# A change to a kernel

A Trainium2 kernel in raw Bass. Each change is traced through the code before it is run; then its result is given, and at the end why.

## The inputs

From the reference program:

~~~python
D_MODEL = 1024
BATCH = 1
SEQ = 1024
DEPTH = 1
HEAD_DIM = 64
N_HEADS_DIL = D_MODEL // (2 * HEAD_DIM)
N_HEADS_NA = D_MODEL // (2 * HEAD_DIM)
WIDTH_DIL = N_HEADS_DIL * HEAD_DIM
WIDTH_NA = N_HEADS_NA * HEAD_DIM
MIX_WIDTH = WIDTH_DIL + WIDTH_NA
DIL_PATTERNS = ((128, 1), (512, 4), (2048, 16))
DIL_BLOCK = 64
GRID_W = 64
NA_WIN_ROWS = 8
NA_WIN_COLS = 16
NA_Q_ROWS = 4
NA_Q_COLS = 16
NA_K_COLS = 32
N_GROUPS = 4
EXPERTS_PER_GROUP = 4
N_EXPERTS = N_GROUPS * EXPERTS_PER_GROUP
TOP_K_EXPERT = 2
D_EXPERT = 256
RMS_EPS = 1e-6
NEG_INF = -1e30
D_MIX = D_MODEL
EPS = 1e-6
GLA_HEADS = 4
GLA_DV_TOTAL = D_MIX // 2
GLA_DK_TOTAL = GLA_DV_TOTAL // 2
GLA_DK = GLA_DK_TOTAL // GLA_HEADS
GLA_DV = GLA_DV_TOTAL // GLA_HEADS
GLA_LOW_RANK = 16
GLA_GATE_NORM = 16.0
GLA_CHUNK = 64
S5_WIDTH = D_MIX // 4
S5_GROUP = 16
S5_GROUPS = S5_WIDTH // S5_GROUP
S5_STATE = 64
S5_DT_MIN = 1e-3
S5_DT_MAX = 1e-1
RG_WIDTH = D_MIX // 4
RG_HEADS = 4
RG_HEAD_DIM = RG_WIDTH // RG_HEADS
def setup_inputs(seed=0):
    out = dict(first_inputs(seed))
    for name, value in second_inputs(seed + 1).items():
        if name != "x":
            out[name + "_2"] = value
    return out
def setup_inputs(seed=0):
    import zlib
    import numpy as np
    out = dict(_drawn_inputs(seed))
    spreads = {}
    factors = {'b_group': 5.342,
     'b_router': 3.451,
     's5_lambda_re_2': 200.0,
     's5_lambda_im_2': 34.92,
     's5_log_dt_2': 30.344,
     's5_c_re_2': 21.416,
     's5_b_re_2': 8.0,
     's5_b_im_2': 8.0,
     's5_c_im_2': 8.0}
    for name, (base, spread) in spreads.items():
        noise = np.random.default_rng([zlib.crc32(name.encode()), seed]).standard_normal(out[name].shape)
        drawn = base * np.exp(spread * noise) if base else spread * noise
        out[name] = __import__('jax').numpy.asarray(drawn.astype(out[name].dtype))
    for name, factor in factors.items():
        out[name] = (out[name] * factor).astype(out[name].dtype)
    return out
~~~

## The kernel

This version passes the check below. Parts that the changes do not touch are left out, as marked.

~~~python
import concourse.bass as bass
from concourse import mybir
from contextlib import ExitStack
import numpy as np
P = 128
S = 1024
D = 1024
NT = D // P
HALF = 512
DH = 64
NH = 16
# ... lines 12 to 18 stand in the diff
F_EXP = 256
NBLK = 2 * S // P + N_EXP - 1
XPG = 6
XBUF = 3
FF = 22
CH = 64
# ... lines 25 to 37 left out
    _at += _n
NCOL = _at
def key_tiles(h, i):
# ... lines 41 to 47 stand in the diff
    y_slots = nc.dram_tensor("y_slots", (NBLK * P, D), f32, kind="Internal").ap()
    ctx = ExitStack()
    with ctx:
        def sb(name, shape, dt=f32):
            return ctx.enter_context(nc.sbuf_tensor(name, shape, dt))
        def sem(name):
# ... lines 54 to 61 stand in the diff
        sp4 = sb("sp4", [P, 2])
        epsc = sb("epsc", [P, 1])
        negm = sb("negm", [P, 4])
# ... lines 65 to 67 left out
        PS = [ctx.enter_context(nc.psum_tensor(f"ps{i}", [P, S], f32)) for i in range(SLOTS)]
        def par(name, c=0, n=1):
            return cst[:, PCOLS[name] + c:PCOLS[name] + c + n]
        def mat(name, c=0, n=P):
            return cst[:, MCOLS[name] + c:MCOLS[name] + c + n]
        ones, ident = mat("ones"), mat("ident")
        mix_ones = ones
        w_loaded = [sem(f"w_loaded{i}") for i in range(RING)]
        mm_done = sem("mm_done")
# ... lines 77 to 80 left out
        s5_loaded = sem("s5_loaded")
# ... lines 82 to 89 left out
        xT_ready, up_ready, hT_ready, y_ready, ysum_ready = (
            sem("xT_ready"), sem("up_ready"), sem("hT_ready"), sem("y_ready"), sem("ysum_ready"))
        ysum_added = sem("ysum_added")
        out_stored = sem("out_stored")
        sq_ready, sq_used, std_ready, normed = sem("sq_ready"), sem("sq_used"), sem("std_ready"), sem("normed")
        eps_set = sem("eps_set")
        qkv_ready = sem("qkv_ready")
        scores_ready, exp_done, probs_ready, pT_ready, heads_done = (
            sem("scores_ready"), sem("exp_done"), sem("probs_ready"), sem("pT_ready"), sem("heads_done"))
        h_ready = sem("h_ready")
        gdiff_ready, gexp_done, tdiff_ready, texp_done = (
# ... lines 101 to 106 stand in the diff
            sem("s5b_ready"), sem("s5bT_ready"), sem("s5x_ready"), sem("s5y_ready"), sem("s5g_ready"), sem("s5s_ready"), sem("s5_ready"))
        s5in_ready, gk_biased, gexps_used, decay_ready, gk_abs, gk_exp, gk_ln, bc_ready, gexps, gprods, klT_ready, state_ready, intra_ready, o_ready, gsilu, gla_ready = (
            sem(n) for n in ("s5in_ready", "gk_biased", "gexps_used", "decay_ready", "gk_abs", "gk_exp", "gk_ln", "bc_ready", "gexps", "gprods", "klT_ready", "state_ready",
                             "intra_ready", "o_ready", "gsilu", "gla_ready"))
        conv0_ready, conv1_ready, gelu_ready, ffact_ready = (
            sem("conv0_ready"), sem("conv1_ready"), sem("gelu_ready"), sem("ffact_ready"))
        dve_link, act_link = sem("dve_link"), sem("act_link")
        final_ready = sem("final_ready")
# ... lines 115 to 117 left out
        U_IN, U_OUT, U_IN2 = 0, 24, 32
# ... lines 119 to 122 left out
        def take(k):
            at[0] += k
            return at[0] - k
        norms = []
        sq_base = [0]
        emptied = {}
        def done(n):
            return n + 1 - sum(c["use"] < n for c in norms)
        def add_norm(src, gain, dst, scratch, tiles, use):
            norms.append(dict(src=src, gain=gain, dst=dst, scratch=scratch, tiles=tiles, use=use, sq0=sq_base[0],
                              index=len(norms)))
            sq_base[0] += tiles
            emptied[use] = (std_ready, len(norms))
# ... lines 136 to 142 stand in the diff
        NU = NH * NT
        use_s, use_t, use_o = {}, {}, {}
        for t in range(NU + LAG_O):
# ... lines 146 to 153 left out
        P_OUT = take(8)
        n_ffn = add_norm(Hp, "norm_ffn", Bp, Wp[10:13], 8, take(1))
# ... lines 156 to 159 left out
        for t in range(NBLK + 2):
            for lag, of in ((0, use_x), (1, use_g), (2, use_y), (1, use_h)):
                if 0 <= t - lag < NBLK:
                    of[t - lag] = take(1)
# ... lines 164 to 175 stand in the diff
        P_KV = take(8)
        P_SC = take(4)
        P_O = []
# ... lines 179 to 191 left out
        emptied[P_ROUTE], emptied[P_RANK] = (gdiff_ready, 1), (rank_read, 1)
# ... lines 193 to 195 left out
        for m in range(8):
            emptied[P_OUT + m] = (h_ready, m + 1)
            emptied[P_XTM + m] = (xtm_ready, m + 1)
            emptied[P_YSUM + m] = (ysum_ready, m + 1)
# ... lines 200 to 228 stand in the diff
              "w2": (368, 8), "t4": (376, 32), "v4b": (408, 32), "c4": (440, 32), "tm": (472, 8), "gs": (480, 8),
              "t5": (488, 32), "nblk": (520, 16), "ends": (536, 16), "start": (552, 16), "fe": (568, NBLK), "fq": (600, NBLK),
# ... lines 231 to 245 left out
        @block.sync
        def _(sp):
# ... lines 248 to 255 stand in the diff
                        sp.wait_ge(blocks_done, sp.value_load(R("ends_i")[0:1, e - XBUF:e - XBUF + 1].bitcast(i32), min_val=1, max_val=NBLK + 1))
                    sp.dma_start(xw[:, (e % XBUF) * XPG * S:(e % XBUF + 1) * XPG * S], w_moe[e]).then_inc(expert_dma[e % XBUF], 16)
                    if e >= 1:
                        sp.wait_ge(expert_dma[(e - 1) % XBUF], 16 * ((e - 1) // XBUF + 1))
                        sp.sem_inc(expert_loaded, 1)
                sp.wait_ge(expert_dma[(N_EXP - 1) % XBUF], 16 * ((N_EXP - 1) // XBUF + 1))
                sp.sem_inc(expert_loaded, 1)
            for i in range(4):
                sp.dma_start(hT[:, 2 * i:2 * i + 2, :], xT[:, 2 * i:2 * i + 2, :]).then_inc(x_loaded[i], 16)
# ... lines 265 to 276 left out
            for t in range(NT):
                sp.wait_ge(final_ready, t + 1)
                sp.dma_start(out[:, t, :], hT[:, t, :]).then_inc(out_stored, 16)
            sp.wait_ge(out_stored, 16 * NT)
        STRIPS = [hT[:, 0:2, :].rearrange("p a b -> p (a b)")[:, 0:STRIP],
                  hT[:, 2:4, :].rearrange("p a b -> p (a b)")[:, 0:STRIP]]
        SB = [hT[:, 4, :], hT[:, 5, :], W[:, 24, :]]
        PT = [hT[:, 6, :], hT[:, 7, :]]
        @block.gpsimd
# ... lines 286 to 292 stand in the diff
                    pool.dma_start(STRIPS[h % 2], dil_strip[h]).then_inc(strip_loaded[h % 2], 16)
                else:
                    pool.dma_start(STRIPS[h % 2][:, 0:NF + NI], na_strip[h - 8]).then_inc(strip_loaded[h % 2], 16)
            pool.wait_ge(heads_done, NU)
            pool.dma_start(hT[:], xT).then_inc(x_again, 16)
# ... lines 298 to 311 left out
            pool.wait_ge(mm_done, done(use_y[NBLK - 1]))
            for tt in range(NT):
                for r, name in enumerate(("p1i", "p2i")):
                    k = (2 * tt + r) % 4
                    if tt >= 2:
# ... lines 317 to 325 stand in the diff
                if n >= SLOTS:
                    pe.wait_ge(*emptied[n - SLOTS])
                return PS[n % SLOTS]
            def unit(u):
                pe.wait_ge(w_loaded[u % RING], 16 * (u // RING + 1))
                return ring[:, u % RING, :]
            def column_tile(u, n, rhs, kt=NT):
                ps, w = slot(n), unit(u)
                for half in range(2):
                    for k in range(kt):
                        mm = pe.matmul(ps[:, half * HALF:(half + 1) * HALF], w[:, k * P:(k + 1) * P],
# ... lines 337 to 354 stand in the diff
                    pe.wait_ge(sq_ready, c["sq0"] + t + 1)
                    for half in range(2):
                        mm = pe.matmul(ps[:, half * HALF:(half + 1) * HALF], ones,
                                       c["scratch"][t % 2][:, half * HALF:(half + 1) * HALF],
                                       start=(t == 0), stop=(t == c["tiles"] - 1))
                    mm.then_inc(sq_used, 1)
            pe.wait_ge(cst_loaded, 16)
            norm(n_mix)
# ... lines 363 to 380 stand in the diff
                pe.wait_ge(probs_ready, u + 1)
                ps = slot(use_t[u])
                for j in range(k1 - k0):
                    mm = pe.transpose(ps[:, j * P:(j + 1) * P], SB[u % 3][:, j * P:(j + 1) * P], ident)
                mm.then_inc(mm_done, 1)
            def mix(u):
                h = u // NT
                k0, k1 = key_tiles(h, u % NT)
# ... lines 389 to 459 left out
            for tt in range(NT):
                pe.wait_ge(ysum_added, tt + 1)
                ps = slot(P_YSUM + tt)
                for k in range(NT):
                    mm = pe.transpose(ps[:, k * P:(k + 1) * P], YG[(2 * tt + 1) % 4][:, k * P:(k + 1) * P], ident)
                mm.then_inc(mm_done, 1)
# ... lines 466 to 521 stand in the diff
                for half in range(2):
                    for k in range(2):
# ... lines 524 to 535 stand in the diff
                ps = slot(P_KLT + m)
                for tt in range(NT):
                    mm = pe.transpose(ps[:, tt * P:(tt + 1) * P], Wp[PG_K + m][:, tt * P:(tt + 1) * P], ident)
                mm.then_inc(mm_done, 1)
            vv = W[:, PG_V:PG_V + 4, :].rearrange("p a (b c) -> p (a b) c", c=HALF)
            for m in range(2):
                pe.wait_ge(klT_ready, m + 1)
                for q4 in range(4):
                    ps = slot(P_KV + 4 * m + q4)
                    for j in range(4):
                        n = 4 * q4 + j
                        r0, tt = (n % 2) * CH, n // 2
# ... lines 548 to 597 left out
        def _(act):
            links = [0]
            def link(ins):
                links[0] += 1
                ins.then_inc(act_link, 1)
                act.wait_ge(act_link, links[0])
            def norm(c, gate=None):
                for t in range(c["tiles"]):
                    if gate is not None:
                        gate(t)
                    if c["sq0"] + t >= 2:
                        act.wait_ge(sq_used, c["sq0"] + t - 1)
                    act.activation(c["scratch"][t % 2], c["src"][t], ACT.Square).then_inc(sq_ready, 1)
                act.wait_ge(sq_used, c["sq0"] + c["tiles"])
                if c["index"]:
                    act.wait_ge(normed, c["index"])
                act.activation(c["scratch"][2], PS[c["use"] % SLOTS][:, :], ACT.Sqrt, bias=epsc[:],
                               scale=1.0 / (P * c["tiles"])).then_inc(std_ready, 1)
# ... lines 616 to 620 left out
            act.wait_ge(normed, 1)
            for m in range(24):
                n = U_QKV + m
                act.wait_ge(mm_done, done(n))
                ps = PS[n % SLOTS]
# ... lines 626 to 634 stand in the diff
                act.wait_ge(scores_ready, u + 1)
                s = SB[u % 3][:, 0:(k1 - k0) * P]
                act.activation(s, s, ACT.Exp, bias=negm[:, u % 4:u % 4 + 1], scale=-1.0,
                               accum_out=den[:, u % 4:u % 4 + 1]).then_inc(exp_done, 1)
            def copy_pT(u):
                k0, k1 = key_tiles(u // NT, u % NT)
                n = use_t[u]
                act.wait_ge(mm_done, done(n))
# ... lines 643 to 684 left out
            def moe_gate(t):
                act.wait_ge(ysum_ready, NT)
            norm(n_fin1, moe_gate)
            def fin1_gate(t):
                act.wait_ge(normed, n_fin1["index"] + 1)
            norm(n_att2, fin1_gate)
# ... lines 691 to 734 stand in the diff
            act.wait_ge(gk_abs, 2)
            link(act.activation(pair(2), pair(2), ACT.Exp, scale=-1.0))
            act.activation(pair(2), pair(2), ACT.Ln, bias=1.0).then_inc(gk_ln, 1)
# ... lines 738 to 777 left out
        def _(dve):
            links = [0]
            def link(ins):
                links[0] += 1
                ins.then_inc(dve_link, 1)
                dve.wait_ge(dve_link, links[0])
            def norm(c, last=None):
                r = c["scratch"][2]
                dve.wait_ge(std_ready, c["index"] + 1)
                link(dve.reciprocal(r, r))
                for t in range(c["tiles"]):
                    g = par(c["gain"], t + (4 if c is n_na else 0))
                    ins = dve.scalar_tensor_tensor(out=c["dst"][t], in0=c["src"][t], scalar=g, in1=r,
                                                   op0=ALU.mult, op1=ALU.mult)
                    if last is not None:
                        ins.then_inc(last, 1)
                if last is None:
                    ins.then_inc(normed, 1)
                    dve.wait_ge(normed, c["index"] + 1)
# ... lines 797 to 1068 left out
            for tt in range(NT):
# ... lines 1070 to 1076 left out
                dve.wait_ge(mm_done, done(P_YSUM + tt))
                cols = hT[:, :, tt * P:(tt + 1) * P]
                dve.tensor_tensor(cols, PS[(P_YSUM + tt) % SLOTS][:, :].rearrange("p (k n) -> p k n", n=P), cols,
# ... lines 1080 to 1088 stand in the diff
                                                   in1=y[:, s_:S], op0=ALU.mult, op1=ALU.add)
                    if s_ < 3:
                        link(ins)
# ... lines 1092 to 1183 stand in the diff
                n = P_GK + m
                dve.wait_ge(mm_done, done(n))
                x = PS[n % SLOTS][:, :]
                dve.tensor_scalar(Wp[m], x, par("gk_bias", m), None, ALU.add).then_inc(gk_biased, 1)
# ... lines 1188 to 1274 left out
    count = ((ad <= 64).astype(int) + ((d % 4 == 0) & (ad <= 256)) + (d % 16 == 0))
# ... lines 1276 to 1289 left out
    return np.ascontiguousarray(np.concatenate([full, inner], axis=2))
# ... lines 1291 to 1293 left out
def pack(i):
# ... lines 1295 to 1299 left out
    def put(name, a, cols=PCOLS):
# ... lines 1301 to 1312 left out
    put("s5_d", tiles(i["s5_d_2"][0]))
# ... lines 1314 to 1317 left out
    put("rg_ba", tiles(i["rg_b_a_2"][0]))
    put("rg_bx", tiles(i["rg_b_x_2"][0]))
    put("rg_lam", tiles(i["rg_lambda_2"][0]))
    put("rg_norm", tiles(i["rg_norm_2"][0]))
# ... lines 1322 to 1333 left out
    rg = np.zeros((P, 4, P), f)
# ... lines 1335 to 1346 left out
    cols = {"dil": [w[:, 512 * n:512 * (n + 1)] for n in range(3)], "na": [w[:, 1536 + 512 * n:1536 + 512 * (n + 1)] for n in range(3)]}
    w_in = column_units(np.concatenate([cols["dil"][0], cols["na"][0], cols["dil"][1], cols["na"][1], cols["dil"][2], cols["na"][2]], 1))
    gate, up = (np.asarray(i[n][0]).reshape(N_EXP, NT, P, F_EXP) for n in ("w_gate", "w_up"))
# ... lines 1350 to 1352 left out
    w_in2 = column_units(np.concatenate([w2[:, 1808:2064], w2[:, 2064:2320], w2[:, 1552:1808], w2[:, 0:512], w2[:, 1024:1536], w2[:, 512:1024]], 1))
    up_u = column_units(i["w_up_2"][0])
# ... lines 1355 to 1373 stand in the diff
    from concourse.bass_utils import run_bass_kernel_spmd
    nc = bacc.Bacc("TRN2", target_bir_lowering=False, num_devices=1)
    arrays = pack({k: np.asarray(v) for k, v in inputs.items()})
    args = [nc.dram_tensor(k, a.shape, mybir.dt.from_np(a.dtype), kind="ExternalInput").ap() for k, a in arrays.items()]
    args.append(nc.dram_tensor("outT", (P, NT, S), mybir.dt.float32, kind="ExternalOutput").ap())
# ... lines 1379 to 1382 left out
~~~

## The check

Each version is built for the chip and then run in the instruction-level simulator with its race detector on. The run must end, and the outputs must be finite and agree with the reference within bounds. A version can fail by a data race, a semaphore race, a deadlock, NaN or inf, wrong values, a read of memory that it has not written, or a refusal by the build. The simulator fills memory that was never written with NaN and refuses most reads of bytes that still belong to an earlier tile.

## Change 1, to the kernel above

~~~diff
--- before.py
+++ after.py
@@ -12,7 +12,7 @@
 NEG = -1e30
 EPS = 1e-6
 SLOTS = 4
-RING = 8
+RING = 4
 STRIP = 1920
 NF, NI = 7 * P, 5 * P
 N_EXP, N_GRP, EPG = 16, 4, 4
@@ -41,7 +41,7 @@
     if h < 8:
         return 0, 8
     return (max(i - 2, 0), min(i + 3, 8)) if 2 <= i <= 5 else ((0, 4) if i < 2 else (4, 8))
-def build(nc, xT, params, w_in, w_out, w_moe, w_in2, w_out2, w_up, w_down, dil_strip, na_strip, s5_mats, out):
+def build(nc, xT, params, w_in, w_out, w_moe, w_in2, w_out2, w_up, w_down, dil_strip, na_strip, s5_b, s5_c, out):
     f32, i32, u32 = mybir.dt.float32, mybir.dt.int32, mybir.dt.uint32
     ALU, ACT, AX = mybir.AluOpType, mybir.ActivationFunctionType, mybir.AxisListType
     x_slots = nc.dram_tensor("x_slots", (NBLK * P, D), f32, kind="Internal").ap()
@@ -54,8 +54,8 @@
             return ctx.enter_context(nc.semaphore(name))
         hT = sb("hT", [P, NT, S])
         ring = sb("ring", [P, RING, NT * P])
-        W = sb("work", [P, 33, S])
-        bT = W[:, 25:33, :]
+        W = sb("work", [P, 37, S])
+        bT = W[:, 29:37, :]
         cst = sb("cst", [P, NCOL])
         small = sb("small", [P, 40, 8])
         s5p = sb("s5p", [P, 26, 8])
@@ -101,6 +101,7 @@
             sem("gdiff_ready"), sem("gexp_done"), sem("tdiff_ready"), sem("texp_done"))
         silu_ready = sem("silu_ready")
         in2_ready = sem("in2_ready")
+        qz_ready, onep_ready, s5v_ready, pool_link, s5c_ready = (sem(n) for n in ("qz_ready", "onep_ready", "s5v_ready", "pool_link", "s5c_ready"))
         conv_ready, gates_ready, tanh_ready, root_ready, ggate_ready, rg_ready = (
             sem("conv_ready"), sem("gates_ready"), sem("tanh_ready"), sem("root_ready"), sem("ggate_ready"), sem("rg_ready"))
         s5b_ready, s5bT_ready, s5x_ready, s5y_ready, s5g_ready, s5s_ready, s5_ready = (
@@ -136,7 +137,7 @@
             return norms[-1]
         Hp = [hT[:, t, :] for t in range(NT)]
         Bp = [bT[:, t, :] for t in range(NT)]
-        Wp = [W[:, t, :] for t in range(25)]
+        Wp = [W[:, t, :] for t in range(29)]
         n_mix = add_norm(Hp, "norm_mix", Bp, Wp[22:25], 8, take(1))
         U_QKV = take(24)
         LAG_T, LAG_O = 2, 3
@@ -164,12 +165,23 @@
         P_YSUM = take(8)
         n_fin1 = add_norm(Hp, "norm_final", Hp, Wp[22:25], 8, take(1))
         n_att2 = add_norm(Hp, "attn_norm", Bp, Wp[22:25], 8, take(1))
-        P_IN2 = take(19)
-        P_RG = take(4)
-        n_rg = add_norm(Wp[2:4], "rg_norm", Bp[6:8], [Wp[4], Wp[5], Wp[19]], 2, take(1))
+        MAIN = [take(1) for _ in range(6)]
         P_S5T = take(2)
-        P_S5 = take(24)
+        P_RG, P_BU, P_CX = [], [], []
+        for c in range(2):
+            P_RG += [take(1), take(1)]
+            MAIN += [take(1)] if c == 0 else [take(1) for _ in range(3)]
+        for j in range(9):
+            if j < 8:
+                P_BU.append(take(2))
+            if j < 4:
+                MAIN.append(take(1))
+            if j >= 1:
+                P_CX.append(take(1))
+        MAIN += [take(1), take(1)]
         P_GLU = take(2)
+        MAIN += [take(1) for _ in range(3)]
+        n_rg = add_norm(Wp[2:4], "rg_norm", Bp[6:8], [Wp[19], Wp[20], Wp[23]], 2, take(1))
         n_s5 = add_norm(Wp[0:2], "s5_norm", Bp[4:6], [Wp[19], Wp[20], Wp[21]], 2, take(1))
         P_GK = take(2)
         P_KLT = take(2)
@@ -200,29 +212,34 @@
             emptied[P_OUT2 + m] = (h_ready, 8 + m + 1)
             emptied[P_DOWN + m] = (h_ready, 16 + m + 1)
             emptied[P_KV + m] = (state_ready, m + 1)
-            emptied[P_S5 + 3 * m] = emptied[P_S5 + 3 * m + 1] = (s5in_ready, m + 1)
-            emptied[P_S5 + 3 * m + 2] = (s5y_ready, m + 1)
+            emptied[P_BU[m]] = emptied[P_BU[m] + 1] = (s5in_ready, m + 1)
+            emptied[P_CX[m]] = (s5y_ready, m + 1)
         for m in range(19):
-            emptied[P_IN2 + m] = (in2_ready, m + 1)
+            emptied[MAIN[m]] = (in2_ready, m + 1)
         for m in range(2):
             emptied[P_S5T + m] = (s5bT_ready, m + 1)
             emptied[P_GLU + m] = (s5s_ready, m + 1)
             emptied[P_GK + m] = (gk_biased, m + 1)
             emptied[P_KLT + m] = (klT_ready, m + 1)
         for m in range(4):
-            emptied[P_RG + m] = (gates_ready, m + 1)
+            emptied[P_RG[m]] = (gates_ready, m + 1)
             emptied[P_SC + m] = (intra_ready, m + 1)
             emptied[P_O[m]] = (o_ready, m + 1)
         for j in range(FF):
             emptied[P_UP + 2 * j] = (conv1_ready, j + 1)
             emptied[P_UP + 2 * j + 1] = (ffact_ready, j + 1)
-        unit_use = [U_QKV + m for m in range(16)] + [U_QKV + 19] * 4 + [U_QKV + 23] * 4 + [P_OUT + m for m in range(8)]
-        unit_use += [P_IN2 + m for m in range(14)] + [P_IN2 + 18] * 4
+        unit_use = [U_QKV + m for m in range(24)] + [P_OUT + m for m in range(8)]
+        unit_use += MAIN[0:18]
         unit_use += [P_OUT2 + m for m in range(8)] + [P_UP + j for j in range(2 * FF)] + [P_DOWN + j // 3 for j in range(24)]
-        Mp = [Wp[0], Wp[1], Wp[18], Wp[22]]
-        PG_U, PG_RX, PG_RG, PG_Q, PG_K, PG_V, PG_G, PG_LOW = 0, 2, 4, 6, 8, 10, 14, 18
+        Mp = Wp[25:29]
+        PG_U, PG_RX, PG_RG, PG_Q, PG_K, PG_V, PG_G = 0, 2, 4, 6, 8, 10, 14
         def pair(p0):
             return W[:, p0:p0 + 2, :]
+        EC, ES, TA, TB = [Wp[19], Wp[21]], [Wp[20], Wp[22]], Wp[23], Wp[24]
+        VR, VI, QA, QB = [Wp[25], Wp[10]], [Wp[26], Wp[11]], Wp[12], Wp[13]
+        BT, YS = [Wp[27], Wp[28]], [Wp[4], Wp[5]]
+        cmat = Wp[18][:, 0:512].rearrange("p (c j n) -> p c j n", c=2, j=8)
+        QZ = [Wp[25], Wp[26]]
         block = ctx.enter_context(nc.Block())
         RV = {"L": (0, 160), "gd": (160, 32), "oh": (192, 32), "gm": (224, 8), "gw": (232, 8), "v4": (240, 32),
               "o1": (272, 32), "o2": (304, 32), "m1": (336, 8), "m2": (344, 8), "d1": (352, 8), "w1": (360, 8),
@@ -248,8 +265,10 @@
             def experts():
                 for e in range(N_EXP):
                     if e == 0:
+                        sp.wait_ge(mm_done, done(use_o[NU - 1]))
+                        sp.wait_ge(heads_done, NU)
+                    if e == 2:
                         sp.wait_ge(mm_done, done(P_RANK - 1))
-                        sp.wait_ge(normed, n_ffn["index"] + 1)
                     if e >= XBUF:
                         if e == XBUF:
                             sp.wait_ge(dispatch_ready, 1)
@@ -286,7 +305,16 @@
         def _(pool):
             pool.memset(epsc[:], EPS).then_inc(eps_set, 1)
             pool.wait_ge(normed, n_mix["index"] + 1)
+            pool.memset(QZ[0][DH:P, :], 0.0)
+            pool.memset(QZ[1][0:DH, :], 0.0)
             for h in range(NH):
+                r = slice((h % 2) * DH, (h % 2 + 1) * DH)
+                if h == 0:
+                    pool.wait_ge(qkv_ready, 8)
+                else:
+                    if h >= 2:
+                        pool.wait_ge(mm_done, done(use_s[NT * (h - 1) - 1]))
+                pool.tensor_copy(QZ[h % 2][r, :], Wp[h // 2][r, :]).then_inc(qz_ready, 1)
                 if h >= 2:
                     pool.wait_ge(scores_ready, NT * (h - 1))
                 if h < 8:
@@ -317,9 +345,25 @@
                         pool.wait_ge(ysum_ready, tt - 1)
                     pool.indirect_dma_start(YG[k], None, y_slots, bass.IndirectOffsetOnAxis(ap=R(name)[:, tt:tt + 1].bitcast(u32), axis=0),
                                             bounds_check=NBLK * P - 1, oob_is_err=True).then_inc(y_gathered[k], 16)
-            pool.wait_ge(rg_ready, 1)
-            pool.wait_ge(normed, n_rg["index"] + 1)
-            pool.dma_start(bT[:, 0:4, :], s5_mats[:, 0:4, :]).then_inc(s5_loaded, 16)
+            pool.wait_ge(ysum_ready, NT)
+            pool.dma_start(W[:, 10:12, :], s5_b).then_inc(s5_loaded, 16)
+            pool.dma_start(Wp[18][:, 0:512], s5_c).then_inc(s5_loaded, 16)
+            links = [0]
+            def link(ins):
+                links[0] += 1
+                ins.then_inc(pool_link, 1)
+                pool.wait_ge(pool_link, links[0])
+            for j in range(8):
+                vr, vi, ec, es = VR[j % 2], VI[j % 2], EC[j % 2], ES[j % 2]
+                pool.wait_ge(s5v_ready, j + 1)
+                if j >= 1:
+                    pool.wait_ge(s5x_ready, j)
+                pool.tensor_tensor(QA, vi, es, ALU.mult)
+                link(pool.tensor_tensor(QB, vr, es, ALU.mult))
+                pool.tensor_tensor(vr, vr, ec, ALU.mult)
+                link(pool.tensor_tensor(vi, vi, ec, ALU.mult))
+                pool.tensor_tensor(vr, vr, QA, ALU.subtract)
+                pool.tensor_tensor(vi, vi, QB, ALU.add).then_inc(s5x_ready, 1)
         @block.tensor
         def _(pe):
             def slot(n):
@@ -337,18 +381,13 @@
                                        rhs[k][:, half * HALF:(half + 1) * HALF], start=(k == 0), stop=(k == kt - 1))
                         if half == 1 and k == kt - 1:
                             mm.then_inc(mm_done, 1)
-            def token_major(u0, n0, lhs):
-                ws = [unit(u0 + j) for j in range(4)]
-                del ws
-                s0 = u0 % RING
+            def token_tile(u, n, lhs):
+                ps, w = slot(n), unit(u)
                 for tt in range(NT):
-                    if tt % 2 == 0:
-                        ps = slot(n0 + tt // 2)
                     for k in range(NT):
-                        mm = pe.matmul(ps[:, (tt % 2) * HALF:(tt % 2 + 1) * HALF], lhs[k][:, tt * P:(tt + 1) * P],
-                                       ring[:, s0:s0 + 4, k * P:(k + 1) * P], start=(k == 0), stop=(k == NT - 1))
-                    if tt % 2 == 1:
-                        mm.then_inc(mm_done, 1)
+                        mm = pe.matmul(ps[:, tt * P:(tt + 1) * P], lhs[k][:, tt * P:(tt + 1) * P],
+                                       w[:, k * P:(k + 1) * P], start=(k == 0), stop=(k == NT - 1))
+                mm.then_inc(mm_done, 1)
             def norm(c):
                 ps = slot(c["use"])
                 for t in range(c["tiles"]):
@@ -363,18 +402,18 @@
             pe.wait_ge(normed, n_mix["index"] + 1)
             for m in range(16):
                 column_tile(U_IN + m, U_QKV + m, Bp)
-            for g in range(2):
-                token_major(U_IN + 16 + 4 * g, U_QKV + 16 + 4 * g, Bp)
+            for m in range(16, 24):
+                token_tile(U_IN + m, U_QKV + m, Bp)
             def scores(u):
                 h, i = u // NT, u % NT
                 k0, k1 = key_tiles(h, i)
-                r0 = (h % 2) * DH
                 ps = slot(use_s[u])
-                q, k = Wp[h // 2], Wp[8 + h // 2]
+                q, k = QZ[h % 2], Wp[8 + h // 2]
+                pe.wait_ge(qz_ready, h + 1)
                 for c0 in range(k0 * P, k1 * P, HALF):
                     c1 = min(c0 + HALF, k1 * P)
-                    mm = pe.matmul(ps[:, c0 - k0 * P:c1 - k0 * P], q[r0:r0 + DH, i * P:(i + 1) * P],
-                                   k[r0:r0 + DH, c0:c1], start=True, stop=True)
+                    mm = pe.matmul(ps[:, c0 - k0 * P:c1 - k0 * P], q[:, i * P:(i + 1) * P],
+                                   k[:, c0:c1], start=True, stop=True)
                 mm.then_inc(mm_done, 1)
             def turn(u):
                 k0, k1 = key_tiles(u // NT, u % NT)
@@ -466,56 +505,62 @@
             norm(n_fin1)
             norm(n_att2)
             pe.wait_ge(normed, n_att2["index"] + 1)
-            for m in range(14):
-                column_tile(U_IN2 + m, P_IN2 + m, Bp)
-            ps = slot(P_IN2 + 14)
-            for half in range(2):
-                for k in range(NT):
-                    mm = pe.matmul(ps[0:16, half * HALF:(half + 1) * HALF], mat("low", k * 16, 16),
-                                   Bp[k][:, half * HALF:(half + 1) * HALF], start=(k == 0), stop=(k == NT - 1))
-            mm.then_inc(mm_done, 1)
-            for j in range(4):
-                unit(U_IN2 + 14 + j)
-            for tt in range(NT):
-                if tt % 2 == 0:
-                    ps = slot(P_IN2 + 15 + tt // 2)
-                for j in range(4):
-                    s0 = (U_IN2 + 14 + j) % RING
-                    c0 = (tt % 2) * HALF + j * P
-                    for k in range(NT):
-                        mm = pe.matmul(ps[:, c0:c0 + P], Bp[k][:, tt * P:(tt + 1) * P], ring[:, s0, k * P:(k + 1) * P],
-                                       start=(k == 0), stop=(k == NT - 1))
-                if tt % 2 == 1:
-                    mm.then_inc(mm_done, 1)
-            pe.wait_ge(conv_ready, 2)
-            for j in range(4):
-                ps = slot(P_RG + j)
-                for half in range(2):
-                    mm = pe.matmul(ps[:, half * HALF:(half + 1) * HALF], mat("rg", j * P),
-                                   Wp[19 + j % 2][:, half * HALF:(half + 1) * HALF], start=True, stop=True)
-                mm.then_inc(mm_done, 1)
-            norm(n_rg)
+            main = [0]
+            def project(count=1):
+                for _ in range(count):
+                    m = main[0]
+                    main[0] += 1
+                    if m < 14:
+                        column_tile(U_IN2 + m, MAIN[m], Bp)
+                    elif m < 18:
+                        token_tile(U_IN2 + m, MAIN[m], Bp)
+                    else:
+                        ps = slot(MAIN[m])
+                        for half in range(2):
+                            for k in range(NT):
+                                mm = pe.matmul(ps[0:16, half * HALF:(half + 1) * HALF], mat("low", k * 16, 16),
+                                               Bp[k][:, half * HALF:(half + 1) * HALF], start=(k == 0), stop=(k == NT - 1))
+                        mm.then_inc(mm_done, 1)
+            project(6)
             pe.wait_ge(s5b_ready, 1)
             for c in range(2):
                 ps = slot(P_S5T + c)
                 for j in range(8):
-                    mm = pe.transpose(ps[:, j * P:(j + 1) * P], Bp[c][:, j * P:(j + 1) * P], ident)
-                mm.then_inc(mm_done, 1)
+                    mm = pe.transpose(ps[:, j * P:(j + 1) * P], Wp[10 + c][:, j * P:(j + 1) * P], ident)
+                mm.then_inc(mm_done, 1)
+            for c in range(2):
+                pe.wait_ge(conv_ready, c + 1)
+                for gate in range(2):
+                    ps = slot(P_RG[2 * c + gate])
+                    for half in range(2):
+                        mm = pe.matmul(ps[:, half * HALF:(half + 1) * HALF], mat("rg", (2 * gate + c) * P),
+                                       Wp[19 + c][:, half * HALF:(half + 1) * HALF], start=True, stop=True)
+                    mm.then_inc(mm_done, 1)
+                project(1 if c == 0 else 3)
             pe.wait_ge(s5bT_ready, 2)
-            for j in range(8):
-                for c in range(2):
-                    ps = slot(P_S5 + 3 * j + c)
+            for j in range(9):
+                if j < 8:
+                    pe.wait_ge(in2_ready, 6)
+                    for c in range(2):
+                        ps = slot(P_BU[j] + c)
+                        for half in range(2):
+                            mm = pe.matmul(ps[:, half * HALF:(half + 1) * HALF], BT[c][:, j * P:(j + 1) * P],
+                                           Wp[PG_U + j // 4][:, half * HALF:(half + 1) * HALF], start=True, stop=True)
+                        mm.then_inc(mm_done, 1)
+                if j < 4:
+                    project()
+                if j >= 1:
+                    i = j - 1
+                    pe.wait_ge(s5x_ready, i + 1)
+                    pe.wait_ge(s5c_ready, 1)
+                    r = 32 * (i % 4)
+                    ps = slot(P_CX[i])
                     for half in range(2):
-                        mm = pe.matmul(ps[:, half * HALF:(half + 1) * HALF], Bp[4 + c][:, j * P:(j + 1) * P],
-                                       Wp[PG_U + j // 4][:, half * HALF:(half + 1) * HALF], start=True, stop=True)
+                        for c, x in enumerate((VR[i % 2], VI[i % 2])):
+                            mm = pe.matmul(ps[r:r + 32, half * HALF:(half + 1) * HALF], cmat[:, c, i, :],
+                                           x[:, half * HALF:(half + 1) * HALF], start=(c == 0), stop=(c == 1))
                     mm.then_inc(mm_done, 1)
-                pe.wait_ge(s5x_ready, j + 1)
-                ps = slot(P_S5 + 3 * j + 2)
-                for half in range(2):
-                    for c in range(2):
-                        mm = pe.matmul(ps[:, half * HALF:(half + 1) * HALF], Bp[2 + c][:, j * P:(j + 1) * P],
-                                       Wp[4 + c][:, half * HALF:(half + 1) * HALF], start=(c == 0), stop=(c == 1))
-                mm.then_inc(mm_done, 1)
+            project(2)
             pe.wait_ge(s5g_ready, 2)
             for m in range(2):
                 ps = slot(P_GLU + m)
@@ -524,12 +569,15 @@
                         mm = pe.matmul(ps[:, half * HALF:(half + 1) * HALF], mat("glu", k * 256 + m * P),
                                        Wp[k][:, half * HALF:(half + 1) * HALF], start=(k == 0), stop=(k == 1))
                 mm.then_inc(mm_done, 1)
+            project(3)
+            norm(n_rg)
             norm(n_s5)
+            pe.wait_ge(in2_ready, 19)
             for m in range(2):
                 ps = slot(P_GK + m)
                 for half in range(2):
                     mm = pe.matmul(ps[:, half * HALF:(half + 1) * HALF], cst[0:16, MCOLS["gkup"] + m * P:MCOLS["gkup"] + (m + 1) * P],
-                                   Wp[PG_LOW][0:16, half * HALF:(half + 1) * HALF], start=True, stop=True)
+                                   Bp[0][0:16, half * HALF:(half + 1) * HALF], start=True, stop=True)
                 mm.then_inc(mm_done, 1)
             pe.wait_ge(gprods, 1)
             for m in range(2):
@@ -626,9 +674,8 @@
                 if m < 16:
                     dst, src = Wp[m], ps[:, :]
                 else:
-                    g, t2 = (m - 16) // 4, (m - 16) % 4
-                    dst = W[:, 16 + 2 * t2:18 + 2 * t2, g * HALF:(g + 1) * HALF]
-                    src = ps[:, :].rearrange("p (a b) -> p a b", a=2)
+                    dst = W[:, 16:24, (m - 16) * P:(m - 15) * P]
+                    src = ps[:, :].rearrange("p (a b) -> p a b", a=NT)
                 act.activation(dst, src, ACT.Copy, scale=DH ** -0.5 if m < 8 else 1.0).then_inc(qkv_ready, 1)
             def expo(u):
                 k0, k1 = key_tiles(u // NT, u % NT)
@@ -691,44 +738,55 @@
             act.wait_ge(normed, n_att2["index"] + 1)
             dsts = [Wp[PG_RX], Wp[PG_RX + 1], Wp[PG_RG], Wp[PG_RG + 1], Wp[PG_U], Wp[PG_U + 1], Wp[PG_Q], Wp[PG_Q + 1],
                     Wp[PG_K], Wp[PG_K + 1]] + [Wp[PG_G + j] for j in range(4)]
-            for m in range(19):
-                n = P_IN2 + m
-                act.wait_ge(mm_done, done(n))
-                ps = PS[n % SLOTS]
-                if m < 14:
-                    dst, src = dsts[m], ps[:, :]
-                elif m == 14:
-                    dst, src = Wp[PG_LOW][0:16, :], ps[0:16, :]
-                else:
-                    dst, src = Wp[PG_V + m - 15], ps[:, :]
-                act.activation(dst, src, ACT.Copy, scale=DH ** -0.5 if m in (6, 7) else 1.0).then_inc(in2_ready, 1)
-            for j in range(4):
-                n = P_RG + j
-                act.wait_ge(mm_done, done(n))
-                act.activation(Wp[21 + j], PS[n % SLOTS][:, :], ACT.Sigmoid,
-                               bias=par("rg_ba" if j < 2 else "rg_bx", j % 2)).then_inc(gates_ready, 1)
-            act.wait_ge(gates_ready, 4)
+            vdst = W[:, PG_V:PG_V + 4, :].rearrange("p a (b c) -> p (a b) c", c=HALF)
+            main = [0]
+            def take_out(count=1):
+                for _ in range(count):
+                    m = main[0]
+                    main[0] += 1
+                    act.wait_ge(mm_done, done(MAIN[m]))
+                    ps = PS[MAIN[m] % SLOTS]
+                    if m < 14:
+                        dst, src = dsts[m], ps[:, :]
+                    elif m < 18:
+                        dst, src = vdst[:, :, (m - 14) * P:(m - 13) * P], ps[:, :].rearrange("p (a b) -> p a b", a=NT)
+                    else:
+                        dst, src = Bp[0][0:16, :], ps[0:16, :]
+                    act.activation(dst, src, ACT.Copy, scale=DH ** -0.5 if m in (6, 7) else 1.0).then_inc(in2_ready, 1)
+            take_out(6)
             for c in range(2):
+                act.wait_ge(mm_done, done(P_S5T + c))
+                act.activation(BT[c], PS[(P_S5T + c) % SLOTS][:, :], ACT.Copy).then_inc(s5bT_ready, 1)
+            for c in range(2):
+                for gate in range(2):
+                    n = P_RG[2 * c + gate]
+                    act.wait_ge(mm_done, done(n))
+                    act.activation(Wp[(23 if gate else 21) + c], PS[n % SLOTS][:, :], ACT.Sigmoid,
+                                   bias=par("rg_bx" if gate else "rg_ba", c)).then_inc(gates_ready, 1)
+                act.wait_ge(gates_ready, 2 * c + 2)
                 act.activation(Wp[21 + c], Wp[21 + c], ACT.Tanh, scale=sp4[:, c:c + 1]).then_inc(tanh_ready, 1)
-            act.wait_ge(tanh_ready, 2)
+                take_out(1 if c == 0 else 3)
             for c in range(2):
-                act.activation(Bp[c], Wp[21 + c], ACT.Sqrt, scale=4.0).then_inc(root_ready, 1)
+                act.wait_ge(in2_ready, 4)
+                act.activation(Wp[PG_RG + c], Wp[PG_RG + c], ACT.Gelu_apprx_tanh).then_inc(ggate_ready, 1)
             for c in range(2):
-                act.activation(Wp[PG_RG + c], Wp[PG_RG + c], ACT.Gelu_apprx_tanh).then_inc(ggate_ready, 1)
-            def rg_gate(t):
-                act.wait_ge(rg_ready, 1)
-            norm(n_rg, rg_gate)
-            for c in range(2):
-                n = P_S5T + c
-                act.wait_ge(mm_done, done(n))
-                act.activation(Bp[4 + c], PS[n % SLOTS][:, :], ACT.Copy).then_inc(s5bT_ready, 1)
+                act.wait_ge(onep_ready, c + 1)
+                act.activation(Wp[21 + c], Wp[21 + c], ACT.Sqrt, scale=4.0).then_inc(root_ready, 1)
+            take_out(4)
             act.wait_ge(s5y_ready, 8)
             for c in range(2):
-                act.activation(Wp[c], Wp[24 - c], ACT.Gelu_apprx_tanh).then_inc(s5g_ready, 1)
+                act.activation(Wp[c], YS[c], ACT.Gelu_apprx_tanh).then_inc(s5g_ready, 1)
+            act.wait_ge(s5x_ready, 8)
+            act.wait_ge(mm_done, done(P_CX[7]))
+            take_out(2)
             for c in range(2):
                 n = P_GLU + c
                 act.wait_ge(mm_done, done(n))
                 act.activation(Wp[22 - c], PS[n % SLOTS][:, :], ACT.Sigmoid, bias=par("b_glu", c)).then_inc(s5s_ready, 1)
+            take_out(3)
+            def rg_gate(t):
+                act.wait_ge(rg_ready, 2)
+            norm(n_rg, rg_gate)
             def s5_gate(t):
                 act.wait_ge(s5_ready, 2)
             norm(n_s5, s5_gate)
@@ -1080,9 +1138,25 @@
                                   ALU.add).then_inc(ysum_ready, 1)
             norm(n_fin1)
             norm(n_att2)
-            dve.wait_ge(in2_ready, 19)
+            dve.wait_ge(s5_loaded, 32)
+            bm, br = [Wp[10], Wp[11]], [Wp[12], Wp[13]]
+            for j in range(8):
+                cols = slice(j * P, (j + 1) * P)
+                dve.tensor_scalar(br[0][:, cols], bm[0][:, cols], s5p[:, 4, j:j + 1], None, ALU.mult)
+                last = dve.tensor_scalar(br[1][:, cols], bm[1][:, cols], s5p[:, 25, j:j + 1], None, ALU.mult)
+            link(last)
+            for j in range(8):
+                cols = slice(j * P, (j + 1) * P)
+                fr = s5p[:, 3, j:j + 1]
+                dve.scalar_tensor_tensor(out=bm[0][:, cols], in0=bm[0][:, cols], scalar=fr, in1=br[1][:, cols],
+                                         op0=ALU.mult, op1=ALU.add)
+                last = dve.scalar_tensor_tensor(out=bm[1][:, cols], in0=bm[1][:, cols], scalar=fr, in1=br[0][:, cols],
+                                                op0=ALU.mult, op1=ALU.add)
+            last.then_inc(s5b_ready, 1)
+            dve.tensor_scalar(Wp[18][:, 256:512], Wp[18][:, 256:512], -1.0, None, ALU.mult).then_inc(s5c_ready, 1)
             for c in range(2):
                 x, y = Wp[PG_RX + c], Wp[19 + c]
+                dve.wait_ge(in2_ready, c + 1)
                 link(dve.tensor_scalar(y, x, par("rg_w", 6 + c), par("rg_cb", c), ALU.mult, ALU.add))
                 for s_ in range(1, 4):
                     ins = dve.scalar_tensor_tensor(out=y[:, s_:S], in0=x[:, 0:S - s_], scalar=par("rg_w", 2 * (3 - s_) + c),
@@ -1092,92 +1166,65 @@
                     else:
                         ins.then_inc(conv_ready, 1)
             dve.wait_ge(conv_ready, 2)
-            dve.wait_ge(tanh_ready, 2)
             for c in range(2):
-                last = dve.tensor_scalar(Bp[2 + c], Wp[21 + c], 1.0, None, ALU.add)
+                xc, th, ix, rc = Wp[19 + c], Wp[21 + c], Wp[23 + c], Wp[25 + c]
+                dve.wait_ge(tanh_ready, c + 1)
+                dve.tensor_scalar(rc, th, 1.0, None, ALU.add).then_inc(onep_ready, 1)
+                dve.wait_ge(onep_ready, c + 1)
+                link(dve.reciprocal(rc, rc))
+                link(dve.tensor_tensor(ix, ix, xc, ALU.mult))
+                link(dve.tensor_scalar(xc, rc, 2.0, -1.0, ALU.mult, ALU.add))
+                dve.wait_ge(root_ready, c + 1)
+                link(dve.tensor_tensor(rc, rc, th, ALU.mult))
+                link(dve.tensor_tensor(ix, ix, rc, ALU.mult))
+                link(dve.tensor_tensor_scan(Wp[PG_RX + c], xc, ix, 0.0, ALU.mult, ALU.add))
+                dve.wait_ge(ggate_ready, c + 1)
+                dve.tensor_tensor(Wp[PG_RX + c], Wp[PG_RX + c], Wp[PG_RG + c], ALU.mult).then_inc(rg_ready, 1)
+            dve.wait_ge(in2_ready, 6)
+            dve.wait_ge(rg_ready, 2)
+            for c in range(2):
+                last = dve.tensor_scalar(YS[c], Wp[PG_U + c], par("s5_d", c), None, ALU.mult)
             link(last)
-            for c in range(2):
-                last = dve.reciprocal(Bp[2 + c], Bp[2 + c])
-            link(last)
-            for c in range(2):
-                dve.tensor_tensor(Wp[23 + c], Wp[23 + c], Wp[19 + c], ALU.mult)
-                last = dve.tensor_scalar(Bp[4 + c], Bp[2 + c], 2.0, -1.0, ALU.mult, ALU.add)
-            link(last)
-            dve.wait_ge(root_ready, 2)
-            for c in range(2):
-                last = dve.tensor_tensor(Bp[2 + c], Bp[2 + c], Bp[c], ALU.mult)
-            link(last)
-            for c in range(2):
-                last = dve.tensor_tensor(Wp[23 + c], Wp[23 + c], Bp[2 + c], ALU.mult)
-            link(last)
-            for c in range(2):
-                last = dve.tensor_tensor_scan(Wp[PG_RX + c], Bp[4 + c], Wp[23 + c], 0.0, ALU.mult, ALU.add)
-            link(last)
-            dve.wait_ge(ggate_ready, 2)
-            for c in range(2):
-                last = dve.tensor_tensor(Wp[PG_RX + c], Wp[PG_RX + c], Wp[PG_RG + c], ALU.mult)
-            last.then_inc(rg_ready, 1)
-            norm(n_rg)
-            dve.wait_ge(s5_loaded, 16)
-            for j in range(8):
-                cols = slice(j * P, (j + 1) * P)
-                fr, fi, nfi = s5p[:, 3, j:j + 1], s5p[:, 4, j:j + 1], s5p[:, 25, j:j + 1]
-                dve.tensor_scalar(Wp[19][:, cols], Bp[0][:, cols], fi, None, ALU.mult)
-                last = dve.tensor_scalar(Wp[20][:, cols], Bp[1][:, cols], nfi, None, ALU.mult)
-            link(last)
-            for j in range(8):
-                cols = slice(j * P, (j + 1) * P)
-                fr = s5p[:, 3, j:j + 1]
-                dve.scalar_tensor_tensor(out=Bp[0][:, cols], in0=Bp[0][:, cols], scalar=fr, in1=Wp[20][:, cols],
-                                         op0=ALU.mult, op1=ALU.add)
-                last = dve.scalar_tensor_tensor(out=Bp[1][:, cols], in0=Bp[1][:, cols], scalar=fr, in1=Wp[19][:, cols],
-                                                op0=ALU.mult, op1=ALU.add)
-            last.then_inc(s5b_ready, 1)
-            ec, es, vr, vi = Wp[2], Wp[3], Wp[19], Wp[20]
-            ta, tb, xr, xi = Wp[21], Wp[22], Wp[4], Wp[5]
-            dve.memset(ec[:, 0:1], 1.0)
-            link(dve.memset(es[:, 0:1], 0.0))
-            for c in range(2):
-                last = dve.tensor_scalar(Wp[24 - c], Wp[PG_U + c], par("s5_d", c), None, ALU.mult)
-            link(last)
+            def s5_out(j):
+                r = slice(32 * (j % 4), 32 * (j % 4) + 32)
+                dve.wait_ge(mm_done, done(P_CX[j]))
+                dve.tensor_tensor(YS[j // 4][r, :], PS[P_CX[j] % SLOTS][r, :], YS[j // 4][r, :], ALU.add).then_inc(s5y_ready, 1)
             for j in range(8):
                 rr = s5p[:, 0, j:j + 1]
+                ec, es, vr, vi = EC[j % 2], ES[j % 2], VR[j % 2], VI[j % 2]
+                if j >= 2:
+                    dve.wait_ge(s5x_ready, j - 1)
+                dve.memset(ec[:, 0:1], 1.0)
+                link(dve.memset(es[:, 0:1], 0.0))
                 for k2 in range(10):
                     n = 1 << k2
                     wc, ws = s5p[:, 5 + 2 * k2, j:j + 1], s5p[:, 6 + 2 * k2, j:j + 1]
-                    dve.tensor_scalar(ta[:, 0:n], es[:, 0:n], ws, None, ALU.mult)
-                    link(dve.tensor_scalar(tb[:, 0:n], ec[:, 0:n], ws, None, ALU.mult))
-                    dve.scalar_tensor_tensor(out=ec[:, n:2 * n], in0=ec[:, 0:n], scalar=wc, in1=ta[:, 0:n],
+                    dve.tensor_scalar(TA[:, 0:n], es[:, 0:n], ws, None, ALU.mult)
+                    link(dve.tensor_scalar(TB[:, 0:n], ec[:, 0:n], ws, None, ALU.mult))
+                    dve.scalar_tensor_tensor(out=ec[:, n:2 * n], in0=ec[:, 0:n], scalar=wc, in1=TA[:, 0:n],
                                              op0=ALU.mult, op1=ALU.subtract)
-                    link(dve.scalar_tensor_tensor(out=es[:, n:2 * n], in0=es[:, 0:n], scalar=wc, in1=tb[:, 0:n],
+                    link(dve.scalar_tensor_tensor(out=es[:, n:2 * n], in0=es[:, 0:n], scalar=wc, in1=TB[:, 0:n],
                                                   op0=ALU.mult, op1=ALU.add))
-                n0 = P_S5 + 3 * j
-                dve.wait_ge(mm_done, done(n0 + 1))
-                bre, bim = PS[n0 % SLOTS][:, :], PS[(n0 + 1) % SLOTS][:, :]
+                dve.wait_ge(mm_done, done(P_BU[j] + 1))
+                if j >= 2:
+                    dve.wait_ge(mm_done, done(P_CX[j - 2]))
+                bre, bim = PS[P_BU[j] % SLOTS][:, :], PS[(P_BU[j] + 1) % SLOTS][:, :]
                 dve.tensor_tensor(vr, bre, ec, ALU.mult)
-                dve.tensor_tensor(ta, bim, es, ALU.mult)
+                dve.tensor_tensor(TA, bim, es, ALU.mult)
                 dve.tensor_tensor(vi, bim, ec, ALU.mult)
-                dve.tensor_tensor(tb, bre, es, ALU.mult).then_inc(s5in_ready, 1)
+                dve.tensor_tensor(TB, bre, es, ALU.mult).then_inc(s5in_ready, 1)
                 dve.wait_ge(s5in_ready, j + 1)
-                dve.tensor_tensor(vr, vr, ta, ALU.add)
-                link(dve.tensor_tensor(vi, vi, tb, ALU.subtract))
+                dve.tensor_tensor(vr, vr, TA, ALU.add)
+                link(dve.tensor_tensor(vi, vi, TB, ALU.subtract))
                 dve.tensor_tensor_scan(vr, rr.to_broadcast([P, S]), vr, 0.0, ALU.mult, ALU.add)
-                link(dve.tensor_tensor_scan(vi, rr.to_broadcast([P, S]), vi, 0.0, ALU.mult, ALU.add))
-                if j:
-                    dve.wait_ge(mm_done, done(n0 - 1))
-                dve.tensor_tensor(xr, vr, ec, ALU.mult)
-                dve.tensor_tensor(ta, vi, es, ALU.mult)
-                dve.tensor_tensor(xi, vi, ec, ALU.mult)
-                link(dve.tensor_tensor(tb, vr, es, ALU.mult))
-                dve.tensor_tensor(xr, xr, ta, ALU.subtract)
-                dve.scalar_tensor_tensor(out=xi, in0=xi, scalar=-1.0, in1=tb, op0=ALU.mult,
-                                         op1=ALU.subtract).then_inc(s5x_ready, 1)
-                dve.wait_ge(mm_done, done(n0 + 2))
-                acc = Wp[24 - j // 4]
-                dve.tensor_tensor(acc, PS[(n0 + 2) % SLOTS][:, :], acc, ALU.add).then_inc(s5y_ready, 1)
+                dve.tensor_tensor_scan(vi, rr.to_broadcast([P, S]), vi, 0.0, ALU.mult, ALU.add).then_inc(s5v_ready, 1)
+                if j >= 1:
+                    s5_out(j - 1)
+            s5_out(7)
             dve.wait_ge(s5s_ready, 2)
             for c in range(2):
                 dve.tensor_tensor(Wp[c], Wp[c], Wp[22 - c], ALU.mult).then_inc(s5_ready, 1)
+            norm(n_rg)
             norm(n_s5)
             bcp, ex = pair(0), pair(2)
             for m in range(2):
@@ -1355,19 +1402,18 @@
     w_up = np.stack([up_u[j // 2 + (j % 2) * FF] for j in range(2 * FF)])
     down = column_units(np.concatenate([i["w_down_2"][0], np.zeros((2 * P, D), f)], 0))
     w_down = np.ascontiguousarray(down.reshape(8, P, 3, NT * P).transpose(0, 2, 1, 3).reshape(24, P, NT * P))
-    mats = np.zeros((P, 4, 8, P), f)
+    bm, cm = np.zeros((P, 2, 8, P), f), np.zeros((P, 2, 8, 32), f)
     for g in range(16):
         r, j, c0 = (g % 2) * 64, g // 2, (g % 8) * 16
-        mats[r:r + 64, 0, j, c0:c0 + 16] = i["s5_b_re_2"][0][g]
-        mats[r:r + 64, 1, j, c0:c0 + 16] = i["s5_b_im_2"][0][g]
-        mats[r:r + 64, 2, j, c0:c0 + 16] = i["s5_c_re_2"][0][g].T
-        mats[r:r + 64, 3, j, c0:c0 + 16] = i["s5_c_im_2"][0][g].T
+        for n, part in enumerate(("re", "im")):
+            bm[r:r + 64, n, j, c0:c0 + 16] = i[f"s5_b_{part}_2"][0][g]
+            cm[r:r + 64, n, j, (g % 2) * 16:(g % 2) * 16 + 16] = i[f"s5_c_{part}_2"][0][g].T
     return {
         "xT": np.ascontiguousarray(x.T.reshape(NT, P, S).transpose(1, 0, 2)),
         "params": cst, "w_in_units": w_in, "w_out_units": column_units(i["w_out"][0]), "w_moe": moe,
         "w_in2_units": w_in2, "w_out2_units": column_units(i["w_out_2"][0]), "w_up_units": w_up, "w_down_units": w_down,
         "dil_strip": dilated_strips(), "na_strip": neighbourhood_strips(np.asarray(i["rpb"][0])),
-        "s5_mats": mats.reshape(P, 4, 8 * P),
+        "s5_b": bm.reshape(P, 2, 8 * P), "s5_c": cm.reshape(P, 512),
     }
 def kernel(**inputs):
     import concourse.bacc as bacc
~~~

### Trace

**1. Hunks in order.**
- RING 8→4. The signature takes s5_b and s5_c.
- W grows 33→37 tiles; bT moves to W[29:37]; Wp has 29 tiles.
- Five new semaphores.
- Uses are renumbered through MAIN, P_RG, P_BU and P_CX, with new `emptied` and `unit_use`. Mp becomes 25:29, PG_LOW goes, and EC/ES/VR/VI/QA/QB/BT/YS/cmat/QZ are new.
- Expert 0 and 2 waits change.
- Pool gains query copies, S5 loads and the S5 rotation.
- PE gets token_tile, zero-padded queries and interleaved S5. ACT and DVE are reordered to match.
- pack makes new s5_b and s5_c.

**2. Space.** The ring loses 4 × 4096 = 16384 bytes per partition and W gains 4 × 4096 = 16384. The printed allocations therefore keep the same total.

**3. Does PE order match use numbers?** `done(n)` needs them equal. With b = MAIN[0]:
- MAIN0-5 are b..b+5, S5T 6,7, RG 8,9, MAIN6 10, RG 11,12, MAIN7-9 13-15.
- BU0 16,17; MAIN10 18; BU1 19,20; MAIN11 21; CX0 22; BU2 23,24; MAIN12 25; CX1 26; BU3 27,28; MAIN13 29; CX2 30; BU4 31,32; CX3 33.
- BU7 40,41; CX6 42; CX7 43; MAIN14,15 44,45; GLU 46,47; MAIN16-18 48-50; norms 51,52; GK 53.

PE runs `project(6)`, S5T, gates with 1 then 3 projections, the nine trips, `project(2)`, GLU, `project(3)`, norm(n_rg), norm(n_s5). MAIN totals 6+1+3+4+2+3 = 19. The numbers match.

**4. Can the slots deadlock?**
- CX0 (22) needs 18 = MAIN10, taken out by `take_out(4)`. That follows the Sqrts, which need only onep_ready from DVE.
- DVE's root_ready wait needs ACT past `take_out(3)`. MAIN7-9 need slots 9, 10 and 11, all emptied by ACT.
- BU2 (23,24) needs BU1, whose s5in comes before DVE waits for CX0.
- CX1 (26) needs CX0, emptied by `s5_out(0)` in trip 1.
- BU5 (34) needs CX2, emptied in trip 3. BU7 (40) needs CX4, emptied in trip 5. CX7 (43) needs CX5, emptied in trip 6.
- GLU0 (46) needs CX6, GLU1 (47) needs CX7, and MAIN16 (48) needs MAIN14. ACT takes MAIN14 out before the GLU sigmoids.

No cycle appears.

**5. Ring of four.** `unit_use` has one use per unit, and `token_tile` holds one unit at a time. Down needs three units together, which fits four. The load loop and the place where it calls experts() are left out.

**6. V layout.** `dst = W[:, 16:24, (m-16)*P:...]` puts token tile a in W[16+a], columns 128(m-16). The old code put the same values there. In token_tile each 128-column group finishes before the next `start` in its bank. The Trainium skill's PSUM page says such a start clears bits, not data, so finished groups survive. For GLA, `vdst` matches `vv`: two token tiles per W tile.

**7. QZ.** The memsets cover rows 64:128 of tile 25 and rows 0:64 of tile 26; the copies fill the other halves. Does qz_ready cover the memsets? Each Q7 core takes instructions in FIFO order and completion joins all cores, as the Trainium skill's GPSIMD reference states, so the later copy's completion covers them. Head 2 waits for use_s[7], head 0's last score; head 15 waits for use_s[111], the last of head 13. Sources wait `qkv_ready, 8`. The other head's key rows meet zeros.

**8. Expert loads.** n_ffn uses scratch Wp[10:13], and experts 0 and 1 no longer wait for `normed`. Does xw cover those tiles? The definition of xw is left out. If it started at tile 0, expert 1 (tiles 6:12) would race the squares. If it started at 13, experts 0 and 1 would be 13:25 and expert 2 would be 25:31, reaching bT, which would fit the later wait at e == 2. The unusual scratch 10:13 suggests the second. The printed lines do not decide.

**9. Loading and scaling B, C.** Pool waits `ysum_ready, NT`, then issues two DMAs on s5_loaded. DVE waits 32, the full total, so both have landed. Tiles 12 and 13 are linked before reuse. PE reads B after s5b_ready. The `-1.0` covers columns 256:512, exactly c=1 of cmat, and PE waits s5c_ready.

**10. RG branch.** Conv waits `in2_ready, c+1`; PE waits `conv_ready, c+1`. Gates go to 21+c and 23+c with the weights at (2*gate+c). DVE overwrites xc after tanh_ready, hence after both gate matmuls. `th + 1` precedes the in-place Sqrt by onep_ready, and root_ready gates the product. Scan inputs are linked. YS is tiles 4,5 = PG_RG, written after `rg_ready, 2`.

**11. S5 loop.**
- j=0: VR/VI are 25,26; EC/ES 19,20. The xc uses are over.
- j=1: VR/VI are 10,11. The S5T transposes reading them completed before BU1, whose count is awaited.
- j=2: EC is rewritten after s5x_ready 1 and VR after done(P_CX[0]).
- j=7: waits are s5x_ready 6 and done(P_CX[5]).

Pool: QB reads vr before vr changes, with a link between. Products are linked before the sums, and the next trip waits for s5x_ready j before touching QA. Signs: vr·ec − vi·es, and vi·ec + vr·es with C_im negated, equals the old product. All Pool operands are SBUF.

**12. CX output.** i=0 writes partitions 0:32, i=3 writes 96:128, i=7 writes 96:128. Those starts are legal for M=32 by the Trainium skill's tensor-engine page. Group g sits at row 32(j%4)+16(g%2) = 16(g%8), and `YS[j//4]` picks the right tile. DVE reads only the written rows.

**13. Tail reuse.**
- V goes to tiles 10:14 after s5x_ready 8 and done(P_CX[7]). Pool's QA/QB and PE's reads are over.
- Sigmoids overwrite 22,21 after the same waits.
- n_rg scratch 19, 20, 23: EC/ES are finished by s5x_ready 8, TA by s5y_ready 8.
- n_s5 reuses 19,20 under sq_used, and 21 after s5_ready 2 and `normed`.
- Bp[6:8] is written after n_rg's std_ready, so after MAIN18's matmuls read Bp.
- Bp[0][0:16] is written by ACT after done(MAIN[18]); PE waits `in2_ready, 19`.
- DVE lost `in2_ready, 19` but regains it through done(P_GK).
- Mp 25:29: last readers CX and BU are complete by then. Its users are left out.

**14. Weighing.** Every printed buffer reuse, slot and count closes. The riskiest printed access is Pool's in-place rotation of VR/VI, closed by s5v_ready, s5x_ready and `done(P_CX[j - 2])`. The open risk is the earlier expert loads against Wp[10:13], which rests on an unseen placement. A race would be the likeliest failure; the forecast is a pass.

Verdict before the run: it passes the check (chance of passing: 73 in 100).

### Result

The version passed the check.

## Why change 1 passed

A near version failed with a data race:

~~~text
RaceCondition: Single-core race (core 0)
WRITE(work) without proper synchronization with prior op READ(work) which is DVE instruction #1551, but this WRITE is only synchronized with DVE instructions through #1549.
Prior Instruction I-15079 : DVE TensorTensor out=[dt.float32@work_set+1024:[[37888, 128], [1, 1024]]] in=[dt.float32@work_set+1024:[[37888, 128], [1, 1024]], dt.float32@work_set+21504:[[37888, 128], [1, 1024]]] op=AluOpType.mult  update:S[s5_ready]++1
[cut]
~~~

From that version to this one:

~~~diff
--- before.py
+++ after.py
@@ -182,5 +182,5 @@
         P_GLU = take(2)
         MAIN += [take(1) for _ in range(3)]
-        n_rg = add_norm(Wp[2:4], "rg_norm", Bp[6:8], [Wp[19], Wp[20], Wp[21]], 2, take(1))
+        n_rg = add_norm(Wp[2:4], "rg_norm", Bp[6:8], [Wp[19], Wp[20], Wp[23]], 2, take(1))
         n_s5 = add_norm(Wp[0:2], "s5_norm", Bp[4:6], [Wp[19], Wp[20], Wp[21]], 2, take(1))
         P_GK = take(2)
~~~

The tightest place is the square-root scratch of `n_rg`. ACT now runs `norm(n_rg, rg_gate)` right after the GLU sigmoids and `take_out(3)`, and `rg_gate` waits only for `rg_ready`, 2. The sigmoids sit in `Wp[22 - c]`, tiles 22 and 21, until DVE multiplies them into `Wp[c]`. Nothing before the Sqrt of `n_rg` waits for `s5_ready`.

The near version put that Sqrt in `Wp[21]`. Its message names the unordered read: DVE TensorTensor with output at offset 1024 (tile 1) and an input at 21504 (tile 21), updating `s5_ready`. That is the c = 1 multiply. The message does not print the writer. It is likely ACT's Sqrt of `n_rg`, since the one of `n_s5` comes after `act.wait_ge(s5_ready, 2)`.

The passing line is `[Wp[19], Wp[20], Wp[23]]`. Tile 23 is `TA`, last read by `dve.tensor_tensor(vr, vr, TA, ALU.add)` at j = 7. ACT has waited `s5y_ready`, 8 and `s5x_ready`, 8 by then. The second wait also frees 19 and 20, which Pool reads as `EC` and `ES`.

The deciding rule comes from code and message: a write needs a semaphore path from the last read of those bytes on another engine.

On a chip. No chip run of this version is shown, and a pass in the simulator leaves that open.

The trace in hindsight. The forecast was right. Step 13 decided it: it closed tiles 19 and 20 by `s5x_ready` 8, `TA` by `s5y_ready` 8, and left tile 21 to `n_s5` "after s5_ready 2". It did not say that 21 would have raced as `n_rg` scratch, and step 14 named Pool's rotation as riskiest instead.

The use numbers 0 to 54 from MAIN[0], the slot chains and the head waits 7 and 111 recount correctly.

Step 8 rested on the unseen definition of `xw`, with a guess that it starts at tile 13. The pass shows no race reported there; it does not reveal the placement. Steps 5 and 13 also left the load loop and the users of `Mp` to unseen lines, and the run found no fault there either.

To carry over. When a norm or similar block is moved to another place in one engine's order (here `n_rg` moved later, behind the GLU sigmoids), recheck each scratch tile against readers on other engines that its gate does not wait for, here the sigmoid tiles 21 and 22 against `rg_ready`.
